# A change to a kernel

A Trainium2 kernel in Tile. Each change is traced through the code before it is run; then its result is given, and at the end why.

## The inputs

From the reference program:

~~~python
D_MODEL = 2048
BATCH = 1
SEQ = 256
DEPTH = 1
N_HEADS = 16
HEAD_DIM = 128
ATT_WIDTH = N_HEADS * HEAD_DIM
MOBA_BLOCK = 256
MOBA_TOPK = 3
QUERY_CHUNK = 32
LRU_WIDTH = D_MODEL
LRU_BLOCKS = 16
LRU_BLOCK_W = LRU_WIDTH // LRU_BLOCKS
CONV_WIDTH = 4
LRU_C = 8.0
D_FF = int(math.ceil(8 * D_MODEL / 3 / 256)) * 256
IN_COLS = 3 * ATT_WIDTH + 2 * LRU_WIDTH + 2 * D_MODEL
SPLIT_POINTS = (ATT_WIDTH, 2 * ATT_WIDTH, 3 * ATT_WIDTH,
                3 * ATT_WIDTH + LRU_WIDTH, 3 * ATT_WIDTH + 2 * LRU_WIDTH,
                3 * ATT_WIDTH + 2 * LRU_WIDTH + D_MODEL)
EPS = 1e-6
NEG_INF = -1e30
kernel_name = "moba_rglru_gated_hybrid"
_drawn_inputs = setup_inputs
def setup_inputs(seed: int = 0) -> dict:
    key = jax.random.key(seed)
    ks = jax.random.split(key, 20)
    L = DEPTH
    nrm = lambda k, shape, fan_in: jax.random.normal(k, shape, jnp.float32) * fan_in ** -0.5
    u = jax.random.uniform(ks[11], (L, LRU_WIDTH), jnp.float32, minval=0.9, maxval=0.999)
    a0 = u ** (1.0 / LRU_C)
    lam = jnp.log(a0) - jnp.log1p(-a0)
    return {
        "x": jax.random.normal(ks[0], (BATCH, SEQ, D_MODEL), jnp.float32),
        "norm1_w": 1.0 + 0.05 * jax.random.normal(ks[1], (L, D_MODEL), jnp.float32),
        "w_in": nrm(ks[2], (L, D_MODEL, IN_COLS), D_MODEL),
        "q_norm_w": 1.0 + 0.05 * jax.random.normal(ks[3], (L, HEAD_DIM), jnp.float32),
        "k_norm_w": 1.0 + 0.05 * jax.random.normal(ks[4], (L, HEAD_DIM), jnp.float32),
        "conv_w": nrm(ks[5], (L, CONV_WIDTH, LRU_WIDTH), CONV_WIDTH),
        "conv_b": 0.01 * jax.random.normal(ks[6], (L, LRU_WIDTH), jnp.float32),
        "w_rg_a": nrm(ks[7], (L, LRU_BLOCKS, LRU_BLOCK_W, LRU_BLOCK_W), LRU_BLOCK_W),
        "b_rg_a": 0.01 * jax.random.normal(ks[8], (L, LRU_WIDTH), jnp.float32),
        "w_rg_x": nrm(ks[9], (L, LRU_BLOCKS, LRU_BLOCK_W, LRU_BLOCK_W), LRU_BLOCK_W),
        "b_rg_x": 0.01 * jax.random.normal(ks[10], (L, LRU_WIDTH), jnp.float32),
        "lru_lambda": lam,
        "w_proj_attn": nrm(ks[12], (L, ATT_WIDTH, D_MODEL), ATT_WIDTH),
        "w_proj_lru": nrm(ks[13], (L, LRU_WIDTH, D_MODEL), LRU_WIDTH),
        "w_out": nrm(ks[14], (L, D_MODEL, D_MODEL), D_MODEL),
        "norm2_w": 1.0 + 0.05 * jax.random.normal(ks[15], (L, D_MODEL), jnp.float32),
        "w_ffn_gate": nrm(ks[16], (L, D_MODEL, D_FF), D_MODEL),
        "w_ffn_up": nrm(ks[17], (L, D_MODEL, D_FF), D_MODEL),
        "w_ffn_down": nrm(ks[18], (L, D_FF, D_MODEL), D_FF),
    }
def setup_inputs(seed=0):
    import zlib
    import numpy as np
    out = dict(_drawn_inputs(seed))
    spreads = {}
    factors = {'q_norm_w': 7.271, 'k_norm_w': 7.168, 'conv_b': 3.803, 'b_rg_a': 64.0, 'b_rg_x': 64.0}
    for name, (base, spread) in spreads.items():
        noise = np.random.default_rng([zlib.crc32(name.encode()), seed]).standard_normal(out[name].shape)
        drawn = base * np.exp(spread * noise) if base else spread * noise
        out[name] = __import__('jax').numpy.asarray(drawn.astype(out[name].dtype))
    for name, factor in factors.items():
        out[name] = (out[name] * factor).astype(out[name].dtype)
    return out
~~~

## The kernel

This version passes the check below.

~~~python
import math
from contextlib import ExitStack
import numpy as np
import concourse.bass as bass
import concourse.tile as tile
from concourse import mybir
from concourse._compat import with_exitstack
F32 = mybir.dt.float32
F32R = mybir.dt.float32r
AF = mybir.ActivationFunctionType
OP = mybir.AluOpType
AX = mybir.AxisListType
P = 128
D = 2048
T = 256
H = 16
HD = 128
DFF = 5632
EPS = 1e-6
CB = 512
KT = 4
NB = D // CB
NF = DFF // CB
SCALE = HD ** -0.5
MASKED = 1e30
V_N1, V_N2, V_CW, V_CB, V_BA, V_BX, V_LAM = 0, 16, 32, 96, 112, 128, 144
V_QN, V_KN = 160, 161
NV = 162
@with_exitstack
def layer(ctx: ExitStack, tc: tile.TileContext, x, xT, vecs, w_in, w_rg_a, w_rg_x,
          w_pa, w_pl, w_out, w_g, w_u, w_d, out):
    nc = tc.nc
    pe, act, dve, pool, sync = nc.tensor, nc.scalar, nc.vector, nc.gpsimd, nc.sync
    const = ctx.enter_context(tc.tile_pool(name="const", bufs=1))
    wp = ctx.enter_context(tc.tile_pool(name="wp", bufs=1))
    arena = ctx.enter_context(tc.tile_pool(name="arena", bufs=1))
    tmp = ctx.enter_context(tc.tile_pool(name="tmp", bufs=1))
    small = ctx.enter_context(tc.tile_pool(name="small", bufs=2))
    dram = ctx.enter_context(tc.tile_pool(name="dram", bufs=1, space=bass.MemoryType.DRAM))
    psum = ctx.enter_context(tc.tile_pool(name="psum", bufs=2, space=bass.MemoryType.PSUM))
    ctx.enter_context(tc.manual_schedule())
    x_rows = x.rearrange("(h p) n -> p h n", p=P)
    xT_rows = xT.rearrange("(k p) t -> p k t", p=P)
    out_rows = out.rearrange("(k p) t -> p k t", p=P)
    pieces = []
    def block_pieces(w, col, nk):
        for k in range(0, nk, KT):
            pieces.append((w, k, col))
    plan = []
    def block(kind, j, w, col, nk):
        plan.append((kind, j, len(pieces), nk // KT))
        block_pieces(w, col, nk)
    for b in range(NB):
        for n, kind in enumerate("qkv"):
            block(kind, b, w_in, n * D + b * CB, D // P)
    for j in range(NB):
        block("ga", j, w_in, 5 * D + j * CB, D // P)
    for j in range(NB):
        block("pa", j, w_pa, j * CB, D // P)
    for b in range(NB):
        block("xr", b, w_in, 3 * D + b * CB, D // P)
        block("yr", b, w_in, 4 * D + b * CB, D // P)
    for jj in range(0, NB, 2):
        for j in (jj, jj + 1):
            block("gl", j, w_in, 6 * D + j * CB, D // P)
        for j in (jj, jj + 1):
            block("pl", j, w_pl, j * CB, D // P)
    for j in range(NB):
        block("wo", j, w_out, j * CB, D // P)
    for j in range(NF):
        block("fg", j, w_g, j * CB, D // P)
        block("fu", j, w_u, j * CB, D // P)
    for j in range(NB):
        block("fd", j, w_d, j * CB, DFF // P)
    raw, parts = {}, {}
    def load(n):
        if n >= len(pieces):
            return
        w, k, c = pieces[n]
        raw[n] = wp.tile([P, KT, CB], F32, name="w_raw", bufs=3)
        src = w[k * P:(k + KT) * P, c:c + CB].rearrange("(k p) n -> p k n", p=P)
        return src if n == 0 else sync.dma_start(raw[n], src)
    def halves_of(r, hi, lo):
        act.activation(hi, r, AF.Copy)
        dve.tensor_tensor(lo, r, hi.bitcast(F32), op=OP.subtract)
    def split(n, step=2):
        if n >= len(pieces):
            return
        parts[n] = []
        for s in range(2):
            r = raw[n][:, 2 * s:2 * s + 2, :]
            hi = wp.tile([P, 2, CB], F32R, name="w_hi", bufs=4)
            lo = wp.tile([P, 2, CB], F32R, name="w_lo", bufs=4)
            parts[n].append((hi, lo))
            if step == 2:
                halves_of(r, hi, lo)
        if step == 2:
            del raw[n]
    vec = const.tile([P, NV], F32, name="vec")
    sync.dma_start(vec, vecs)
    def v(base, k=0):
        return vec[:, base + k:base + k + 1]
    def act_block(tag, name):
        return arena.tile([P, 2, KT, T], F32R, name=name, tag=tag)
    hT = [act_block(f"h{c}", "hT") for c in range(NB)]
    xc = [tmp.tile([P, KT, T], F32, name="xc", tag=f"t{c}") for c in range(NB)]
    def load_x(c):
        sync.dma_start(xc[c], xT_rows[:, c * KT:(c + 1) * KT, :])
    def scaled_part(dst, src, base, c, k):
        s = v(base, c * KT + k)
        act.activation(dst[:, 0, k, :], src[:, k, :], AF.Copy, scale=s)
        dve.scalar_tensor_tensor(dst[:, 1, k, :], src[:, k, :], s, dst[:, 0, k, :].bitcast(F32),
                                 op0=OP.mult, op1=OP.subtract)
    def scaled_parts(dst, src, base, c):
        for k in range(KT):
            scaled_part(dst, src, base, c, k)
    src0 = load(0)
    for k in range(KT):
        sync.dma_start(xc[0][:, k], xT_rows[:, k, :])
        sync.dma_start(raw[0][:, k], src0[:, k])
    load_x(1)
    load(1)
    load_x(2)
    load(2)
    load_x(3)
    split(0, 1)
    for k in range(KT):
        scaled_part(hT[0], xc[0], V_N1, 0, k)
        hi, lo = parts[0][k // 2]
        halves_of(raw[0][:, k], hi[:, k % 2], lo[:, k % 2])
    del raw[0]
    ones = const.tile([P, P], F32, name="ones")
    ident = const.tile([P, P], F32, name="ident")
    dist = const.tile([P, 3 * P], F32, name="dist")
    mhalf = const.tile([P, 16], F32, name="mhalf")
    pool.memset(ones, 1.0)
    pool.memset(mhalf, -0.5)
    pool.affine_select(ident, ones, pattern=[[-1, P]], base=0, channel_multiplier=1,
                       compare_op=OP.is_equal, fill=0.0)
    pool.iota(dist[:, :P], pattern=[[-1, P]], base=0, channel_multiplier=1,
              allow_small_or_imprecise_dtypes=True)
    pool.iota(dist[:, P:], pattern=[[-1, 2 * P]], base=P, channel_multiplier=1,
              allow_small_or_imprecise_dtypes=True)
    pool.affine_select(dist[:, :P], dist[:, :P], pattern=[[-1, P]], base=0, channel_multiplier=1,
                       compare_op=OP.is_ge, fill=MASKED)
    pool.affine_select(dist[:, P:], dist[:, P:], pattern=[[-1, 2 * P]], base=P, channel_multiplier=1,
                       compare_op=OP.is_ge, fill=MASKED)
    def rsqrt_mean(name, ss, n, width, where=small):
        r = where.tile([P, width], F32, name=name)
        pool.tensor_scalar(r, ss, 1.0 / n, EPS, op0=OP.mult, op1=OP.add)
        pool.tensor_tensor(r, r, mhalf[:, :width], op=OP.pow)
        return r
    st = {}
    def rows_of(r):
        box = const.tile([P, T], F32, name="rb")
        def on_pe():
            t = aux()
            for h in range(2):
                pe.transpose(t[:, h * P:(h + 1) * P], r[:, h:h + 1].to_broadcast([P, P]), ident)
            later(1, lambda: act.activation(box, t[:, :T], AF.Copy))
        later(1, on_pe, True)
        return box
    def first_norm():
        ss = const.tile([P, 2], F32, name="ss1")
        xh = []
        for h in range(2):
            t = arena.tile([P, D], F32, name="x_h", tag=f"m{8 + h}")
            sync.dma_start(t, x_rows[:, h, :])
            xh.append(t)
        def square(h):
            j = arena.tile([P, D], F32, name="x_sq", tag="m10")
            act.activation(j, xh[h], AF.Square, accum_out=ss[:, h:h + 1])
            if h == 1:
                st["rstd1"] = rsqrt_mean("rstd1", ss, D, 2, const)
                st["rb1"] = rows_of(st["rstd1"])
        later(2, lambda: square(0))
        later(3, lambda: square(1))
    cpos = const.tile([P, 16], F32, name="cpos")
    cneg = const.tile([P, 16], F32, name="cneg")
    def softplus_consts():
        lam = vec[:, V_LAM:V_LAM + 16]
        a, e, z, z2, q = (const.tile([P, 16], F32, name=f"sp{i}") for i in range(5))
        dve.tensor_scalar(a, lam, -1.0, None, op0=OP.mult)
        dve.tensor_tensor(e, a, lam, op=OP.max)
        act.activation(e, e, AF.Exp, scale=-1.0)
        dve.tensor_scalar(z, e, 2.0, None, op0=OP.add)
        dve.reciprocal(z, z)
        dve.tensor_tensor(z, z, e, op=OP.mult)
        dve.tensor_tensor(z2, z, z, op=OP.mult)
        dve.tensor_scalar(q, z2, 1.0 / 19, None, op0=OP.mult)
        for n in (17, 15, 13, 11, 9, 7, 5, 3):
            dve.scalar_tensor_tensor(q, q, 1.0 / n, z2, op0=OP.add, op1=OP.mult)
        dve.scalar_tensor_tensor(q, q, 1.0, z, op0=OP.add, op1=OP.mult)
        dve.tensor_scalar(a, a, 0.0, None, op0=OP.max)
        dve.scalar_tensor_tensor(a, q, 2.0, a, op0=OP.mult, op1=OP.add)
        dve.tensor_scalar(cpos, a, 8.0, None, op0=OP.mult)
        dve.tensor_scalar(cneg, a, -8.0, None, op0=OP.mult)
    tasks = []
    now = [0]
    order = [0]
    def later(delay, fn, on_pe=False):
        order[0] += 1
        tasks.append((now[0] + delay, order[0], on_pe, fn))
    def run_due():
        due = sorted(t for t in tasks if t[0] <= now[0] and not t[2])
        for t in due:
            tasks.remove(t)
            t[3]()
        due = sorted(t for t in tasks if t[0] <= now[0] and t[2])
        if due:
            tasks.remove(due[0])
            due[0][3]()
    def aux():
        return psum.tile([P, 2 * CB], F32, name="aux", tag="aux")
    def transposed(src):
        t = aux()
        tv = t.rearrange("p (k h t) -> p k h t", k=KT, h=2)
        for k in range(KT):
            for h in range(2):
                pe.transpose(tv[:, k, h, :], src[:, h, k * P:(k + 1) * P], ident)
        return t
    def parts_of(dst, src):
        halves_of(src, dst[:, 0], dst[:, 1])
    def half_tile(tag, name, pool_=None, **kw):
        return (pool_ or tmp).tile([P, 2, CB], F32, name=name, tag=tag, **kw)
    def rows(r):
        return r[:, None, :].to_broadcast([P, KT, T])
    def feat(t):
        return t.rearrange("p (k t) -> p k t", k=KT)
    def feat_tile(tag, name, pool_=None):
        return (pool_ or tmp).tile([P, KT, T], F32, name=name, tag=tag)
    attT, lruT, merged, h2T, mid = [], [], [], [], []
    heads = {}
    def qk_done(kind, b, acc):
        def evac():
            s = half_tile("t0" if kind == "q" else "t1", kind + "s")
            for h in range(2):
                act.activation(s[:, h], acc[:, h], AF.Copy, scale=st["rstd1"][:, h:h + 1])
            sq = half_tile("m8", "sq", arena)
            dve.tensor_tensor(sq, s, s, op=OP.mult)
            ss = small.tile([P, 8], F32, name="ss")
            dve.tensor_reduce(ss, sq.rearrange("p h (n d) -> p (h n) d", d=HD), axis=AX.X, op=OP.add)
            r = rsqrt_mean("rq", ss, HD, 8)
            def scale():
                sv = s.rearrange("p h (n d) -> p (h n) d", d=HD)
                dve.tensor_tensor(sv, sv, r[:, :, None].to_broadcast([P, 8, HD]), op=OP.mult)
                def on_pe():
                    t = transposed(s)
                    def after():
                        d = arena.tile([P, KT, T], F32, name=kind + "T", tag="m4" if kind == "q" else "m5")
                        act.activation(d.rearrange("p k t -> p (k t)"), t, AF.Copy,
                                       scale=v(V_QN if kind == "q" else V_KN))
                        heads[kind, b] = d
                        if kind == "k":
                            scores(b)
                    later(1, after)
                later(1, on_pe, True)
            later(1, scale)
        later(3 if kind == "q" and b == 0 else 1, evac)
    def v_done(b, acc):
        def evac():
            s = half_tile(f"m{9 + b % 2}", "vs", arena)
            for h in range(2):
                act.activation(s[:, h], acc[:, h], AF.Copy, scale=st["rstd1"][:, h:h + 1])
            heads["v", b] = s
        later(1, evac)
    def scores(b):
        box = {}
        def on_pe(pair):
            qT, kT = heads["q", b], heads["k", b]
            t = aux().rearrange("p (a n) -> p a n", a=2)
            for a in range(2):
                hd = 2 * pair + a
                pe.matmul(t[:, a, :P], qT[:, hd, :P], kT[:, hd, :P], start=True, stop=True)
                pe.matmul(t[:, a, P:3 * P], qT[:, hd, P:], kT[:, hd, :], start=True, stop=True,
                          skip_group_check=True)
            def after():
                if pair == 0:
                    box["z"] = arena.tile([P, KT, 3 * P], F32, name="z", tag="m6")
                z = box["z"]
                for a in range(2):
                    hd = 2 * pair + a
                    slope = 2.0 ** (-8.0 * (KT * b + hd + 1) / H)
                    dve.scalar_tensor_tensor(z[:, hd], dist, -slope / SCALE, t[:, a, :3 * P],
                                             op0=OP.mult, op1=OP.add)
                if pair == 1:
                    mx = small.tile([P, 2, KT], F32, name="mx")
                    dve.tensor_reduce(mx[:, 0], z[:, :, :P], axis=AX.X, op=OP.max)
                    dve.tensor_reduce(mx[:, 1], z[:, :, P:], axis=AX.X, op=OP.max)
                    dve.tensor_scalar(mx, mx, -SCALE, None, op0=OP.mult)
                    later(1, lambda: exps(z, mx))
            later(1, after)
        def exps(z, mx):
            sums = small.tile([P, 2, KT], F32, name="sums")
            for hd in range(KT):
                for h, sl in ((0, slice(0, P)), (1, slice(P, 3 * P))):
                    act.activation(z[:, hd, sl], z[:, hd, sl], AF.Exp, bias=mx[:, h, hd:hd + 1],
                                   scale=SCALE, accum_out=sums[:, h, hd:hd + 1])
            later(1, lambda: normal(z, sums))
        def normal(z, sums):
            dve.reciprocal(sums, sums)
            for hd in range(KT):
                for h, sl in ((0, slice(0, P)), (1, slice(P, 3 * P))):
                    dve.tensor_scalar(z[:, hd, sl], z[:, hd, sl], sums[:, h, hd:hd + 1], None, op0=OP.mult)
            later(1, lambda: turn(z, 0), True)
            later(1, lambda: turn(z, 1), True)
        def turn(z, pair):
            t = aux().rearrange("p (a n) -> p a n", a=2)
            for a in range(2):
                hd = 2 * pair + a
                pe.transpose(t[:, a, :P], z[:, hd, :P], ident)
                pe.transpose(t[:, a, P:2 * P], z[:, hd, P:2 * P], ident)
                pe.transpose(t[:, a, 2 * P:3 * P], z[:, hd, 2 * P:], ident)
            def after():
                if pair == 0:
                    box["pT"] = arena.tile([P, KT, 3 * P], F32, name="pT", tag="m7")
                act.activation(box["pT"][:, 2 * pair:2 * pair + 2], t[:, :, :3 * P], AF.Copy)
                if pair == 1:
                    later(0, values, True)
            later(1, after)
        def values():
            pT, vs = box["pT"], heads["v", b]
            t = aux()
            tv = t.rearrange("p (k t) -> p k t", k=KT)
            for hd in range(KT):
                c = slice(hd * HD, (hd + 1) * HD)
                pe.matmul(tv[:, hd, :], vs[:, 0, c], pT[:, hd, :T], start=True, stop=False,
                          skip_group_check=True)
                pe.matmul(tv[:, hd, P:], vs[:, 1, c], pT[:, hd, T:], start=False, stop=True,
                          skip_group_check=True)
            def after():
                d = act_block(f"m{b}", "attT")
                parts_of(d, tv)
                attT.append(d)
            later(1, after)
        later(1, lambda: on_pe(0), True)
        later(1, lambda: on_pe(1), True)
    sg = {}
    def gate_of(s, acc):
        dve.tensor_tensor(s, acc, rows(st["rb1"]), op=OP.mult)
        act.activation(s, s, AF.Sigmoid)
    def ga_done(j, acc):
        def evac():
            if j % 2 == 0:
                sg["pair"] = arena.tile([P, 2, KT, T], F32, name="s", tag=f"m{8 + j // 2}")
            sg[j] = sg["pair"][:, j % 2]
            gate_of(sg[j], acc)
        later(1, evac)
    def pa_done(j, acc):
        later(1, lambda: dve.tensor_tensor(sg[j], acc, sg[j], op=OP.mult))
    def gl_done(j, acc):
        def evac():
            sg["l", j] = feat_tile(f"t{j % 2}", "sl")
            gate_of(sg["l", j], acc)
        later(1, evac)
    def pl_done(j, acc):
        def evac():
            s = sg["l", j]
            dve.tensor_tensor(s, acc, s, op=OP.mult)
            dve.tensor_tensor(s, s, sg[j], op=OP.add)
            d = act_block(f"m{j}", "merged")
            parts_of(d, s)
            merged.append(d)
        later(1, evac)
    lru = {}
    def xr_done(b, acc):
        wg = tmp.tile([P, 2, KT, P], F32, name="wg", tag=f"t{b % 2}")
        for i, w in enumerate((w_rg_a, w_rg_x)):
            sync.dma_start(wg[:, i], w[KT * b:KT * b + KT].rearrange("n c d -> c n d"))
        def conv():
            xp = arena.tile([P, KT, T + 4], F32, name="xp", tag="m3")
            u = arena.tile([P, KT, T], F32, name="u", tag="m0")
            dve.memset(xp[:, :, 0:3], 0.0)
            dve.tensor_tensor(xp[:, :, 3:T + 3], acc, rows(st["rb1"]), op=OP.mult)
            for n in range(KT):
                f = KT * b + n
                dve.tensor_scalar(u[:, n], xp[:, n, 0:T], v(V_CW, f), v(V_CB, f), op0=OP.mult, op1=OP.add)
                for k in range(1, 4):
                    dve.scalar_tensor_tensor(u[:, n], xp[:, n, k:k + T], v(V_CW + 16 * k, f), u[:, n],
                                             op0=OP.mult, op1=OP.add)
            later(1, lambda: gate(0, u, wg), True)
            later(1, lambda: gate(1, u, wg), True)
        def gate(i, u, wg):
            t = aux()
            for n in range(KT):
                pe.matmul(t[:, n * T:(n + 1) * T], wg[:, i, n, :], u[:, n, :], start=True, stop=True,
                          skip_group_check=True)
            def after():
                if i == 0:
                    lru["g"] = arena.tile([P, 2, KT, T], F32, name="ri", tag="m1")
                g = lru["g"]
                for n in range(KT):
                    act.activation(g[:, i, n], t[:, n * T:(n + 1) * T], AF.Sigmoid,
                                   bias=v((V_BA, V_BX)[i], KT * b + n))
                if i == 1:
                    later(1, lambda: decay(u, g))
            later(1, after)
        def decay(u, g):
            at = arena.tile([P, 2, KT, T], F32, name="at", tag="m2")
            for n in range(KT):
                f = KT * b + n
                act.activation(at[:, 0, n], g[:, 0, n], AF.Exp, scale=cneg[:, f:f + 1])
                act.activation(at[:, 1, n], g[:, 0, n], AF.Tanh, scale=cpos[:, f:f + 1])
            later(1, lambda: factor(u, g, at))
        def factor(u, g, at):
            dve.tensor_tensor(g[:, 0], at[:, 0], at[:, 0], op=OP.mult)
            dve.scalar_tensor_tensor(at[:, 1], g[:, 0], 1.0, at[:, 1], op0=OP.add, op1=OP.mult)
            dve.tensor_tensor(u, u, g[:, 1], op=OP.mult)
            later(1, lambda: act.activation(at[:, 1], at[:, 1], AF.Sqrt))
            later(2, lambda: scan(u, at))
        def scan(u, at):
            dve.tensor_tensor(u, u, at[:, 1], op=OP.mult)
            hs = arena.tile([P, KT, T], F32, name="hs", tag="m10")
            for n in range(KT):
                dve.tensor_tensor_scan(hs[:, n], at[:, 0, n], u[:, n], 0.0, OP.mult, OP.add)
            lru["h", b] = hs
        later(1, conv)
    def yr_done(b, acc):
        def evac():
            s = feat_tile(f"t{2 + b % 2}", "yr")
            dve.tensor_tensor(s, acc, rows(st["rb1"]), op=OP.mult)
            act.activation(s, s, AF.Gelu_apprx_tanh)
            later(5, lambda: product(s))
        def product(s):
            dve.tensor_tensor(s, s, lru["h", b], op=OP.mult)
            d = act_block(f"m{4 + b}", "lruT")
            parts_of(d, s)
            lruT.append(d)
        later(1, evac)
    x1d = dram.tile([P, NB, KT, T], F32, name="x1d")
    def wo_done(j, acc):
        xb = feat_tile(f"t{j % 2}", "xb")
        sync.dma_start(xb, xT_rows[:, j * KT:(j + 1) * KT, :])
        def evac():
            dve.tensor_tensor(xb, acc, xb, op=OP.add)
            pool.dma_start(x1d[:, j], xb)
            d = act_block(f"h{j}", "h2T")
            scaled_parts(d, xb, V_N2, j)
            h2T.append(d)
            if j == 0:
                st["sq"] = feat_tile("t2", "sq")
                act.activation(st["sq"], xb, AF.Square)
            else:
                q = feat_tile("t3", "sqj")
                act.activation(q, xb, AF.Square)
                dve.tensor_tensor(st["sq"], st["sq"], q, op=OP.add)
            if j == NB - 1:
                norm2()
        later(1, evac)
    def norm2():
        sq = st["sq"]
        dve.tensor_tensor(sq[:, 0:2], sq[:, 0:2], sq[:, 2:4], op=OP.add)
        dve.tensor_tensor(sq[:, 0], sq[:, 0], sq[:, 1], op=OP.add)
        def sums():
            t = aux()
            for h in range(2):
                pe.matmul(t[:, h:h + 1], sq[:, 0, h * P:(h + 1) * P], ones[:, 0:1], start=True, stop=True,
                          skip_group_check=True)
            def after():
                ss = const.tile([P, 2], F32, name="ss2")
                act.activation(ss, t[:, 0:2], AF.Copy)
                st["rb2"] = rows_of(rsqrt_mean("rstd2", ss, D, 2, const))
            later(1, after)
        later(1, sums, True)
    ff = {}
    def fg_done(j, acc):
        def evac():
            g, s = feat_tile(f"t{j % 2}", "fg"), feat_tile("t2", "fs")
            dve.tensor_tensor(g, acc, rows(st["rb2"]), op=OP.mult)
            act.activation(s, g, AF.Sigmoid)
            def silu():
                dve.tensor_tensor(g, g, s, op=OP.mult)
                ff[j] = g
            later(1, silu)
        later(4 if j == 0 else 1, evac)
    def fu_done(j, acc):
        def evac():
            u = feat_tile("t3", "fu")
            dve.tensor_tensor(u, acc, rows(st["rb2"]), op=OP.mult)
            dve.tensor_tensor(u, u, ff[j], op=OP.mult)
            d = act_block(f"m{j}", "mid")
            parts_of(d, u)
            mid.append(d)
        later(3 if j == 0 else 1, evac)
    def fd_done(j, acc):
        xb = feat_tile(f"t{j % 2}", "x1")
        sync.dma_start(xb, x1d[:, j])
        def evac():
            dve.tensor_tensor(xb, acc, xb, op=OP.add)
            sync.dma_start(out_rows[:, j * KT:(j + 1) * KT], xb)
        if j < NB - 1:
            later(1, evac)
        else:
            ff["last"] = (xb, acc)
    def last_evac(f):
        xb, acc = ff["last"]
        dve.tensor_tensor(xb[:, f], acc[:, f], xb[:, f], op=OP.add)
        (sync, act)[f % 2].dma_start(out_rows[:, (NB - 1) * KT + f], xb[:, f])
    left = {"pa": attT, "pl": lruT, "wo": merged, "fg": h2T, "fu": h2T, "fd": mid}
    done = {"q": lambda b, a: qk_done("q", b, a), "k": lambda b, a: qk_done("k", b, a), "v": v_done,
            "ga": ga_done, "pa": pa_done, "xr": xr_done, "yr": yr_done, "gl": gl_done, "pl": pl_done,
            "wo": wo_done, "fg": fg_done, "fu": fu_done, "fd": fd_done}
    def tokens_first(acc, a, n, first, last):
        for k in range(KT):
            hi, lo = (p[:, k % 2, :] for p in parts[n][k // 2])
            for h in range(2):
                ah, al = (a[:, s, k, h * P:(h + 1) * P] for s in range(2))
                o = acc[:, h, :]
                pe.matmul(o, ah, hi, start=(first and k == 0), stop=False)
                pe.matmul(o, ah, lo, start=False, stop=False)
                pe.matmul(o, al, hi, start=False, stop=(last and k == KT - 1))
    def features_first(acc, a, n, first, last, order=None):
        for k, f in order or [(k, f) for k in range(KT) for f in range(KT)]:
            hi, lo = (p[:, k % 2, f * P:(f + 1) * P] for p in parts[n][k // 2])
            ah, al = a[:, 0, k, :], a[:, 1, k, :]
            o = acc[:, f, :]
            pe.matmul(o, hi, ah, start=(first and k == 0 and f % 2 == 0), stop=False, skip_group_check=True)
            pe.matmul(o, hi, al, start=False, stop=False, skip_group_check=True)
            pe.matmul(o, lo, ah, start=False, stop=(last and k == KT - 1), skip_group_check=True)
    for kind, j, n0, count in plan:
        rows_first = kind in "qkv"
        acc = psum.tile([P, 2, CB] if rows_first else [P, KT, T], F32, name="acc", tag="acc")
        src = left.get(kind, hT)
        for i in range(count):
            n = n0 + i
            if n:
                load(n + 2)
            if 0 < n + 1 < NB:
                scaled_parts(hT[n + 1], xc[n + 1], V_N1, n + 1)
            split(n + 1)
            first, last = i == 0, i == count - 1
            if rows_first:
                tokens_first(acc, src[i], n, first, last)
            elif n < len(pieces) - 1:
                features_first(acc, src[i], n, first, last)
            else:
                done[kind](j, acc)
                for f in range(KT):
                    features_first(acc, src[i], n, first, last, [(k, f) for k in range(KT)])
                    last_evac(f)
                break
            del parts[n]
            if n == 1:
                first_norm()
            if n == 48:
                softplus_consts()
            if last:
                done[kind](j, acc)
            run_due()
            now[0] += 1
    while tasks:
        run_due()
        now[0] += 1
_INS = ["x", "xT", "vecs", "w_in", "w_rg_a", "w_rg_x", "w_proj_attn", "w_proj_lru", "w_out",
        "w_ffn_gate", "w_ffn_up", "w_ffn_down"]
def kernel(**inputs):
    import concourse.bacc as bacc
    from concourse.bass_utils import run_bass_kernel_spmd
    a = {k: np.asarray(v) for k, v in inputs.items()}
    def cols(v):
        return v.reshape(-1, P).T
    given = {
        "x": a["x"][0],
        "xT": a["x"][0].T,
        "vecs": np.concatenate(
            [cols(a["norm1_w"][0]), cols(a["norm2_w"][0])]
            + [cols(a["conv_w"][0, k]) for k in range(4)]
            + [cols(a[k][0]) for k in ("conv_b", "b_rg_a", "b_rg_x", "lru_lambda", "q_norm_w", "k_norm_w")],
            axis=1),
    }
    for k in _INS[3:]:
        given[k] = a[k][0]
    nc = bacc.Bacc("TRN2", target_bir_lowering=False, num_devices=1)
    arrays, args = {}, []
    for name in _INS:
        arr = np.ascontiguousarray(given[name])
        arrays[f"in_{name}"] = arr
        args.append(nc.dram_tensor(f"in_{name}", arr.shape, mybir.dt.from_np(arr.dtype), kind="ExternalInput").ap())
    args.append(nc.dram_tensor("out_0", (D, T), F32, kind="ExternalOutput").ap())
    with tile.TileContext(nc) as tc:
        layer(tc, *args)
    r = run_bass_kernel_spmd(nc, [arrays], core_ids=[0])
    return np.ascontiguousarray(r.results[0]["out_0"].T).reshape(1, T, D)
~~~

## The check

Each version is built for the chip and then run in the instruction-level simulator with its race detector on. The run must end, and the outputs must be finite and agree with the reference within bounds. A version can fail by a data race, a semaphore race, a deadlock, NaN or inf, wrong values, a read of memory that it has not written, or a refusal by the build. The simulator fills memory that was never written with NaN and refuses most reads of bytes that still belong to an earlier tile. Tile gives a tile its slot at its first write; tiles of one tag take their slots in the order in which the code first writes them, while other ready work may be reordered; a deadlock over slots is found when the kernel is built.

## Change 1, to the kernel above

~~~diff
--- before.py
+++ after.py
@@ -60,11 +60,9 @@
     for b in range(NB):
         block("xr", b, w_in, 3 * D + b * CB, D // P)
         block("yr", b, w_in, 4 * D + b * CB, D // P)
-    for jj in range(0, NB, 2):
-        for j in (jj, jj + 1):
-            block("gl", j, w_in, 6 * D + j * CB, D // P)
-        for j in (jj, jj + 1):
-            block("pl", j, w_pl, j * CB, D // P)
+        block("gl", b, w_in, 6 * D + b * CB, D // P)
+    for j in range(NB):
+        block("pl", j, w_pl, j * CB, D // P)
     for j in range(NB):
         block("wo", j, w_out, j * CB, D // P)
     for j in range(NF):
@@ -96,6 +94,9 @@
                 halves_of(r, hi, lo)
         if step == 2:
             del raw[n]
+    first = const.tile([P, 1], F32, name="first")
+    dve.memset(first, 1.0)
+    act.activation(first, first, AF.Copy, scale=first)
     vec = const.tile([P, NV], F32, name="vec")
     sync.dma_start(vec, vecs)
     def v(base, k=0):
@@ -160,21 +161,32 @@
             later(1, lambda: act.activation(box, t[:, :T], AF.Copy))
         later(1, on_pe, True)
         return box
-    def first_norm():
-        ss = const.tile([P, 2], F32, name="ss1")
-        xh = []
-        for h in range(2):
-            t = arena.tile([P, D], F32, name="x_h", tag=f"m{8 + h}")
-            sync.dma_start(t, x_rows[:, h, :])
-            xh.append(t)
-        def square(h):
-            j = arena.tile([P, D], F32, name="x_sq", tag="m10")
-            act.activation(j, xh[h], AF.Square, accum_out=ss[:, h:h + 1])
-            if h == 1:
-                st["rstd1"] = rsqrt_mean("rstd1", ss, D, 2, const)
-                st["rb1"] = rows_of(st["rstd1"])
-        later(2, lambda: square(0))
-        later(3, lambda: square(1))
+    def square(c, src, tags, name):
+        if c == 0:
+            st["sq"] = feat_tile(tags[0], "sq", tags[2])
+            act.activation(st["sq"], src, AF.Square)
+        else:
+            q = feat_tile(tags[1], "sqj", tags[2])
+            act.activation(q, src, AF.Square)
+            dve.tensor_tensor(st["sq"], st["sq"], q, op=OP.add)
+        if c == NB - 1:
+            norm(name)
+    def norm(name):
+        sq = st["sq"]
+        dve.tensor_tensor(sq[:, 0:2], sq[:, 0:2], sq[:, 2:4], op=OP.add)
+        dve.tensor_tensor(sq[:, 0], sq[:, 0], sq[:, 1], op=OP.add)
+        def sums():
+            t = aux()
+            for h in range(2):
+                pe.matmul(t[:, h:h + 1], sq[:, 0, h * P:(h + 1) * P], ones[:, 0:1], start=True, stop=True,
+                          skip_group_check=True)
+            def after():
+                ss = const.tile([P, 2], F32, name="ss" + name)
+                act.activation(ss, t[:, 0:2], AF.Copy)
+                st["rstd" + name] = rsqrt_mean("rstd" + name, ss, D, 2, const)
+                st["rb" + name] = rows_of(st["rstd" + name])
+            later(1, after)
+        later(1, sums, True)
     cpos = const.tile([P, 16], F32, name="cpos")
     cneg = const.tile([P, 16], F32, name="cneg")
     def softplus_consts():
@@ -211,7 +223,7 @@
             tasks.remove(due[0])
             due[0][3]()
     def aux():
-        return psum.tile([P, 2 * CB], F32, name="aux", tag="aux")
+        return psum.tile([P, 2 * CB], F32, name="aux", tag="aux", bufs=1)
     def transposed(src):
         t = aux()
         tv = t.rearrange("p (k h t) -> p k h t", k=KT, h=2)
@@ -220,7 +232,15 @@
                 pe.transpose(tv[:, k, h, :], src[:, h, k * P:(k + 1) * P], ident)
         return t
     def parts_of(dst, src):
-        halves_of(src, dst[:, 0], dst[:, 1])
+        act.activation(dst[:, 0], src, AF.Copy)
+        later(1, lambda: dve.tensor_tensor(dst[:, 1], src, dst[:, 0].bitcast(F32), op=OP.subtract))
+    def gather(acc, dst, then):
+        def half(g):
+            d = dst[:, 2 * g:2 * g + 2]
+            act.activation(d, acc[g][:, :, 1, :], AF.Copy)
+            dve.tensor_tensor(d, acc[g][:, :, 0, :], d, op=OP.add)
+        later(0, lambda: half(0))
+        later(1, lambda: (half(1), then()))
     def half_tile(tag, name, pool_=None, **kw):
         return (pool_ or tmp).tile([P, 2, CB], F32, name=name, tag=tag, **kw)
     def rows(r):
@@ -336,51 +356,60 @@
         later(1, lambda: on_pe(0), True)
         later(1, lambda: on_pe(1), True)
     sg = {}
-    def gate_of(s, acc):
-        dve.tensor_tensor(s, acc, rows(st["rb1"]), op=OP.mult)
+    def gate_of(s):
+        dve.tensor_tensor(s, s, rows(st["rb1"]), op=OP.mult)
         act.activation(s, s, AF.Sigmoid)
     def ga_done(j, acc):
-        def evac():
-            if j % 2 == 0:
-                sg["pair"] = arena.tile([P, 2, KT, T], F32, name="s", tag=f"m{8 + j // 2}")
-            sg[j] = sg["pair"][:, j % 2]
-            gate_of(sg[j], acc)
-        later(1, evac)
+        if j % 2 == 0:
+            sg["pair"] = arena.tile([P, 2, KT, T], F32, name="s", tag=f"m{8 + j // 2}")
+        sg[j] = sg["pair"][:, j % 2]
+        gather(acc, sg[j], lambda: gate_of(sg[j]))
     def pa_done(j, acc):
-        later(1, lambda: dve.tensor_tensor(sg[j], acc, sg[j], op=OP.mult))
+        t = feat_tile(f"t{j % 2}", "pa")
+        gather(acc, t, lambda: dve.tensor_tensor(sg[j], t, sg[j], op=OP.mult))
     def gl_done(j, acc):
-        def evac():
-            sg["l", j] = feat_tile(f"t{j % 2}", "sl")
-            gate_of(sg["l", j], acc)
-        later(1, evac)
+        if j < 2:
+            s = (lru["u"], lru["h"])[j][:, 1]
+        else:
+            s = feat_tile(f"t{2 + j}", "sl")
+        sg["l", j] = s
+        gather(acc, s, lambda: gate_of(s))
     def pl_done(j, acc):
-        def evac():
-            s = sg["l", j]
-            dve.tensor_tensor(s, acc, s, op=OP.mult)
-            dve.tensor_tensor(s, s, sg[j], op=OP.add)
+        t = feat_tile(f"t{j % 2}", "pl")
+        def then():
+            dve.tensor_tensor(t, t, sg["l", j], op=OP.mult)
+            dve.tensor_tensor(t, t, sg[j], op=OP.add)
             d = act_block(f"m{j}", "merged")
-            parts_of(d, s)
+            parts_of(d, t)
             merged.append(d)
-        later(1, evac)
+        gather(acc, t, then)
     lru = {}
     def xr_done(b, acc):
         wg = tmp.tile([P, 2, KT, P], F32, name="wg", tag=f"t{b % 2}")
         for i, w in enumerate((w_rg_a, w_rg_x)):
             sync.dma_start(wg[:, i], w[KT * b:KT * b + KT].rearrange("n c d -> c n d"))
-        def conv():
-            xp = arena.tile([P, KT, T + 4], F32, name="xp", tag="m3")
-            u = arena.tile([P, KT, T], F32, name="u", tag="m0")
-            dve.memset(xp[:, :, 0:3], 0.0)
-            dve.tensor_tensor(xp[:, :, 3:T + 3], acc, rows(st["rb1"]), op=OP.mult)
-            for n in range(KT):
+        if b == 0:
+            lru["u"] = arena.tile([P, 2, KT, T], F32, name="u", tag="m0")
+            lru["h"] = arena.tile([P, 2, KT, T], F32, name="hs", tag="m10")
+        u, hs = lru["u"][:, 0], lru["h"][:, 0]
+        xp = arena.tile([P, KT, T + 4], F32, name="xp", tag="m3")
+        dve.memset(xp[:, :, 0:3], 0.0)
+        xv = xp[:, :, 3:T + 3]
+        def scaled():
+            dve.tensor_tensor(xv, xv, rows(st["rb1"]), op=OP.mult)
+            later(1, lambda: conv(0))
+            later(2, lambda: conv(1))
+        def conv(g):
+            for n in (2 * g, 2 * g + 1):
                 f = KT * b + n
                 dve.tensor_scalar(u[:, n], xp[:, n, 0:T], v(V_CW, f), v(V_CB, f), op0=OP.mult, op1=OP.add)
                 for k in range(1, 4):
                     dve.scalar_tensor_tensor(u[:, n], xp[:, n, k:k + T], v(V_CW + 16 * k, f), u[:, n],
                                              op0=OP.mult, op1=OP.add)
-            later(1, lambda: gate(0, u, wg), True)
-            later(1, lambda: gate(1, u, wg), True)
-        def gate(i, u, wg):
+            if g == 1:
+                later(1, lambda: gate(0), True)
+                later(1, lambda: gate(1), True)
+        def gate(i):
             t = aux()
             for n in range(KT):
                 pe.matmul(t[:, n * T:(n + 1) * T], wg[:, i, n, :], u[:, n, :], start=True, stop=True,
@@ -393,108 +422,89 @@
                     act.activation(g[:, i, n], t[:, n * T:(n + 1) * T], AF.Sigmoid,
                                    bias=v((V_BA, V_BX)[i], KT * b + n))
                 if i == 1:
-                    later(1, lambda: decay(u, g))
+                    later(1, lambda: decay(g))
             later(1, after)
-        def decay(u, g):
+        def decay(g):
             at = arena.tile([P, 2, KT, T], F32, name="at", tag="m2")
             for n in range(KT):
                 f = KT * b + n
                 act.activation(at[:, 0, n], g[:, 0, n], AF.Exp, scale=cneg[:, f:f + 1])
                 act.activation(at[:, 1, n], g[:, 0, n], AF.Tanh, scale=cpos[:, f:f + 1])
-            later(1, lambda: factor(u, g, at))
-        def factor(u, g, at):
+            later(1, lambda: factor(g, at))
+        def factor(g, at):
             dve.tensor_tensor(g[:, 0], at[:, 0], at[:, 0], op=OP.mult)
             dve.scalar_tensor_tensor(at[:, 1], g[:, 0], 1.0, at[:, 1], op0=OP.add, op1=OP.mult)
             dve.tensor_tensor(u, u, g[:, 1], op=OP.mult)
             later(1, lambda: act.activation(at[:, 1], at[:, 1], AF.Sqrt))
-            later(2, lambda: scan(u, at))
-        def scan(u, at):
+            later(2, lambda: scan(at))
+        def scan(at):
             dve.tensor_tensor(u, u, at[:, 1], op=OP.mult)
-            hs = arena.tile([P, KT, T], F32, name="hs", tag="m10")
             for n in range(KT):
                 dve.tensor_tensor_scan(hs[:, n], at[:, 0, n], u[:, n], 0.0, OP.mult, OP.add)
-            lru["h", b] = hs
-        later(1, conv)
+        gather(acc, xv, scaled)
     def yr_done(b, acc):
-        def evac():
-            s = feat_tile(f"t{2 + b % 2}", "yr")
-            dve.tensor_tensor(s, acc, rows(st["rb1"]), op=OP.mult)
+        s = feat_tile(f"t{2 + b % 2}", "yr")
+        def then():
+            dve.tensor_tensor(s, s, rows(st["rb1"]), op=OP.mult)
             act.activation(s, s, AF.Gelu_apprx_tanh)
-            later(5, lambda: product(s))
-        def product(s):
-            dve.tensor_tensor(s, s, lru["h", b], op=OP.mult)
+            later(6, product)
+        def product():
+            dve.tensor_tensor(s, s, lru["h"][:, 0], op=OP.mult)
             d = act_block(f"m{4 + b}", "lruT")
             parts_of(d, s)
             lruT.append(d)
-        later(1, evac)
+        gather(acc, s, then)
     x1d = dram.tile([P, NB, KT, T], F32, name="x1d")
+    res = {}
+    def residual(j, src):
+        res[j] = feat_tile(f"t{j % 2}", "xb")
+        sync.dma_start(res[j], src)
+    def add(xb, acc, f):
+        for s in (1, 0):
+            dve.tensor_tensor(xb[:, f], acc[f.start // 2][:, f.start % 2:(f.stop - 1) % 2 + 1, s, :],
+                              xb[:, f], op=OP.add)
     def wo_done(j, acc):
-        xb = feat_tile(f"t{j % 2}", "xb")
-        sync.dma_start(xb, xT_rows[:, j * KT:(j + 1) * KT, :])
-        def evac():
-            dve.tensor_tensor(xb, acc, xb, op=OP.add)
+        xb = res[j]
+        def then():
+            add(xb, acc, slice(2, 4))
             pool.dma_start(x1d[:, j], xb)
             d = act_block(f"h{j}", "h2T")
             scaled_parts(d, xb, V_N2, j)
             h2T.append(d)
-            if j == 0:
-                st["sq"] = feat_tile("t2", "sq")
-                act.activation(st["sq"], xb, AF.Square)
-            else:
-                q = feat_tile("t3", "sqj")
-                act.activation(q, xb, AF.Square)
-                dve.tensor_tensor(st["sq"], st["sq"], q, op=OP.add)
-            if j == NB - 1:
-                norm2()
-        later(1, evac)
-    def norm2():
-        sq = st["sq"]
-        dve.tensor_tensor(sq[:, 0:2], sq[:, 0:2], sq[:, 2:4], op=OP.add)
-        dve.tensor_tensor(sq[:, 0], sq[:, 0], sq[:, 1], op=OP.add)
-        def sums():
-            t = aux()
-            for h in range(2):
-                pe.matmul(t[:, h:h + 1], sq[:, 0, h * P:(h + 1) * P], ones[:, 0:1], start=True, stop=True,
-                          skip_group_check=True)
-            def after():
-                ss = const.tile([P, 2], F32, name="ss2")
-                act.activation(ss, t[:, 0:2], AF.Copy)
-                st["rb2"] = rows_of(rsqrt_mean("rstd2", ss, D, 2, const))
-            later(1, after)
-        later(1, sums, True)
+            square(j, xb, ("t2", "t3", tmp), "2")
+        later(0, lambda: add(xb, acc, slice(0, 2)))
+        later(1, then)
     ff = {}
     def fg_done(j, acc):
-        def evac():
-            g, s = feat_tile(f"t{j % 2}", "fg"), feat_tile("t2", "fs")
-            dve.tensor_tensor(g, acc, rows(st["rb2"]), op=OP.mult)
+        g = feat_tile(f"t{j % 2}", "fg")
+        def scaled():
+            s = feat_tile("t2", "fs")
+            dve.tensor_tensor(g, g, rows(st["rb2"]), op=OP.mult)
             act.activation(s, g, AF.Sigmoid)
-            def silu():
-                dve.tensor_tensor(g, g, s, op=OP.mult)
-                ff[j] = g
-            later(1, silu)
-        later(4 if j == 0 else 1, evac)
+            later(1, lambda: silu(s))
+        def silu(s):
+            dve.tensor_tensor(g, g, s, op=OP.mult)
+            ff[j] = g
+        gather(acc, g, lambda: later(3 if j == 0 else 0, scaled))
     def fu_done(j, acc):
-        def evac():
-            u = feat_tile("t3", "fu")
-            dve.tensor_tensor(u, acc, rows(st["rb2"]), op=OP.mult)
+        u = feat_tile("t3", "fu")
+        def scaled():
+            dve.tensor_tensor(u, u, rows(st["rb2"]), op=OP.mult)
             dve.tensor_tensor(u, u, ff[j], op=OP.mult)
             d = act_block(f"m{j}", "mid")
             parts_of(d, u)
             mid.append(d)
-        later(3 if j == 0 else 1, evac)
+        gather(acc, u, lambda: later(2 if j == 0 else 0, scaled))
     def fd_done(j, acc):
-        xb = feat_tile(f"t{j % 2}", "x1")
-        sync.dma_start(xb, x1d[:, j])
-        def evac():
-            dve.tensor_tensor(xb, acc, xb, op=OP.add)
+        xb = res[j]
+        def then():
+            add(xb, acc, slice(2, 4))
             sync.dma_start(out_rows[:, j * KT:(j + 1) * KT], xb)
-        if j < NB - 1:
-            later(1, evac)
-        else:
-            ff["last"] = (xb, acc)
-    def last_evac(f):
-        xb, acc = ff["last"]
-        dve.tensor_tensor(xb[:, f], acc[:, f], xb[:, f], op=OP.add)
+        later(0, lambda: add(xb, acc, slice(0, 2)))
+        later(1, then)
+    def last_evac(acc, f):
+        xb = res[NB - 1]
+        add(xb, acc, slice(f, f + 1))
         (sync, act)[f % 2].dma_start(out_rows[:, (NB - 1) * KT + f], xb[:, f])
     left = {"pa": attT, "pl": lruT, "wo": merged, "fg": h2T, "fu": h2T, "fd": mid}
     done = {"q": lambda b, a: qk_done("q", b, a), "k": lambda b, a: qk_done("k", b, a), "v": v_done,
@@ -509,17 +519,21 @@
                 pe.matmul(o, ah, hi, start=(first and k == 0), stop=False)
                 pe.matmul(o, ah, lo, start=False, stop=False)
                 pe.matmul(o, al, hi, start=False, stop=(last and k == KT - 1))
-    def features_first(acc, a, n, first, last, order=None):
-        for k, f in order or [(k, f) for k in range(KT) for f in range(KT)]:
-            hi, lo = (p[:, k % 2, f * P:(f + 1) * P] for p in parts[n][k // 2])
-            ah, al = a[:, 0, k, :], a[:, 1, k, :]
-            o = acc[:, f, :]
-            pe.matmul(o, hi, ah, start=(first and k == 0 and f % 2 == 0), stop=False, skip_group_check=True)
-            pe.matmul(o, hi, al, start=False, stop=False, skip_group_check=True)
-            pe.matmul(o, lo, ah, start=False, stop=(last and k == KT - 1), skip_group_check=True)
+    def features_first(acc, a, n, first, last, fs=range(KT)):
+        for g in range(2):
+            mine = [(k, f) for k in range(KT) for f in fs if f // 2 == g]
+            for k, f in mine:
+                hi, lo = (p[:, k % 2, f * P:(f + 1) * P] for p in parts[n][k // 2])
+                o = acc[g][:, f % 2]
+                start, stop = first and k == 0, last and k == KT - 1
+                pe.matmul(o, hi, a[:, :, k, :], start=start, stop=False, skip_group_check=True)
+                pe.matmul(o[:, 0, :], lo, a[:, 0, k, :], start=False, stop=stop, skip_group_check=True)
     for kind, j, n0, count in plan:
         rows_first = kind in "qkv"
-        acc = psum.tile([P, 2, CB] if rows_first else [P, KT, T], F32, name="acc", tag="acc")
+        if rows_first:
+            acc = psum.tile([P, 2, CB], F32, name="acc", tag="acc", bufs=3)
+        else:
+            acc = [psum.tile([P, 2, 2, T], F32, name="acc", tag="acc", bufs=3) for g in range(2)]
         src = left.get(kind, hT)
         for i in range(count):
             n = n0 + i
@@ -529,19 +543,22 @@
                 scaled_parts(hT[n + 1], xc[n + 1], V_N1, n + 1)
             split(n + 1)
             first, last = i == 0, i == count - 1
+            if i == count - 2 and kind == "wo":
+                residual(j, xT_rows[:, j * KT:(j + 1) * KT, :])
+            if i == count - 2 and kind == "fd":
+                residual(j, x1d[:, j])
             if rows_first:
                 tokens_first(acc, src[i], n, first, last)
             elif n < len(pieces) - 1:
                 features_first(acc, src[i], n, first, last)
             else:
-                done[kind](j, acc)
                 for f in range(KT):
-                    features_first(acc, src[i], n, first, last, [(k, f) for k in range(KT)])
-                    last_evac(f)
+                    features_first(acc, src[i], n, first, last, [f])
+                    last_evac(acc, f)
                 break
             del parts[n]
-            if n == 1:
-                first_norm()
+            if n < NB:
+                square(n, xc[n], ("m8", "m9", arena), "1")
             if n == 48:
                 softplus_consts()
             if last:
~~~

### Trace

**Step 1. The hunks, in order.**
- Plan: the "gl" blocks move into the xr/yr loop, and "pl" becomes one run of four blocks.
- `first`: a const [P,1] tile, a DVE memset, an ACT copy.
- `first_norm` is replaced by `square`/`norm`, on tags m8/m9 (norm 1) or t2/t3 (norm 2), with names `ss1/ss2`, `rstd`, `rb`.
- `aux` goes to `bufs=1` and `acc` to `bufs=3`.
- `parts_of`: the low half is put off by `later(1, ...)`.
- `gather`: evacuates the two acc tiles in two steps.
- pa/gl/pl: new tags. `gl` 0 and 1 live in `lru["u"][:, 1]` and `lru["h"][:, 1]`.
- xr/yr: u (m0) and hs (m10) become persistent, and product moves to `later(6, ...)`.
- wo/fd: residual loads one piece before the block's last, with two-step adds.
- `features_first`: acc[g] is [P,2,2,T], with one N=512 matmul and one N=256 matmul.

**Step 2. PSUM space and banks.** acc is 3 × 4 KiB and aux is 4 KiB, together 16 KiB, exactly 8 banks. `o = acc[g][:, f % 2]` is 2 × 256 fp32, one whole bank. `start` is set once per f at k = 0, so each bank is cleared by its own group. The Trainium skill's PSUM page says `first_mm` clears the whole bank, and no other group shares it. Column half 0 holds hi·ah + lo·ah and half 1 holds hi·al; `gather` adds the halves. The sum is right. Each DVE operation has one PSUM input.

**Step 3. Clock.** `now[0]` equals n at every `run_due()`, which comes after the matmuls of piece n. Pieces: qkv 0–47, ga 48–63, pa 64–79, xr/yr/gl for b at 80+12b to 91+12b, pl 128–143, wo 144–159, fg/fu 160–247, fd 248–291.

**Step 4. acc slots.** Do two tiles per block fit in three slots? Block A takes s0, s1. Block B's acc[0] takes s2, and its acc[1] needs s0, whose reader `later(0, lambda: half(0))` is issued at A's last piece, before B's first matmul. s1 is read at the next run_due, before block C. From qkv: q3 and k3 are evacuated at 40 and 44, so ga0 finds two slots, and v3 is read at 48. This closes.

**Step 5. norm 1.** `square` runs at n = 0..3, and norm at 3. PE sums come at 4, `rstd1` at 5, the transpose at 6, the rb1 copy at 7. q0's evac is at 6, after 5. m8 is reused by "sq" at 6, after the sums at 4. This is in order.

**Step 6. aux with one slot.** Every reader except one runs at the step after its PE task, before that step's PE task. The exception is `parts_of(d, tv)`, whose subtract reads aux one step later still. Would a PE task slip between? Relative to 12b: turns at 17 and 18; the next q transpose (due 18) at 19; `values` (due 19) at 20; high half at 21, low half at 22. The next k transpose is due at 22 and PE tasks go after the others, so nothing writes aux at 21. For b = 3, values is at 55 and the halves at 56 and 57, with no rival. No slot cycle here.

**Step 7. xr/yr chain, b = 0.** xr is done at 83: half 0 at 83; half 1 and scaling at 84; conv at 85 and 86; gates at 87 and 88; sigmoids end at 89; decay 90; factor 91; sqrt 92; scan 93. yr is done at 87: half 1 and Gelu at 88; product at 88 + 6 = 94, after scan. The high half is written at 94 and the low half at 95. The next user of t2 is at 111. Tag order holds, and hs is read before the next scan at 105.

**Step 8. Are deferred low halves written before their first matmul?**
- attT[3]: low half at 57, first use 67. Fine.
- merged[3]: pl 3 done at 143, `then` at 144, low half at 145, first use 147. Fine.
- mid[10]: fu done at 247, then 248, scaled 249, low half 250, used at 258. Fine.
- lruT[3]: yr 3 covers 120–123, so done at 123. `then` runs at 124, and `later(6, product)` is due at 130. At run_due(130) the high half is issued, `later(1, ...)` sets the subtract for 131, and `lruT.append(d)` happens at once. The pl block 0 covers 128–131, with i = 3 at n = 131 using `src[3]` = lruT[3].

In iteration 131 `features_first(acc, src[i], n, first, last)` precedes `run_due()`. `pe.matmul(o, hi, a[:, :, k, :], ...)` spans both halves, `a[:, 1]` included. The subtract writing `dst[:, 1]` is issued only afterwards. A dependency tracker can only order that write after the read, so no semaphore repairs it.

**Step 9. What those bytes hold.** lruT[3] is on m7, 8 KiB per partition; its low half is bytes 4096–8191. The earlier m7 tile is `pT`, [P,4,384] fp32, 6144 bytes. So k = 0 and k = 1 of the low half read bytes last written as pT, and k = 2, 3 read bytes nobody has written. The slot does belong to lruT[3], since the high half was its first write. No cycle arises: pT's last reader was at 55.

**Step 10. Remaining places.** m0: merged[0] is written at 132, after `sg["l", 0]` is read in the same `then`, and the last scan is at 129. m1, m2 and m3 were last read at 127, 129 and 122. fg 0: scaled at 167, rb2 written at 164. fu 0: scaled at 170, ff[0] set at 168. Later fu: scaled at 177 against silu at 174. fd residual: t0 is loaded at 257, and fg 10's last read is at 249. `add` with slice(3,4) gives acc[1][:, 1:2], which is correct. h2T[3] is complete at 160 and used at 163.

**Step 11. Weighing.** The one fault found is certain on every schedule, since it lies in program order: the n = 131 matmul reads the low half of lruT[3] before any instruction has written it. The first read touches old pT bytes, which the simulator refuses; NaN could follow only if that read were let through. The forecast is a read of unwritten or foreign tile memory.

Verdict before the run: it reads memory that it has not written, or goes out of bounds (chance of passing: 4 in 100).

### Result

The version read memory that it had not written, or went out of bounds.

~~~text
RuntimeError: Attempt to read data for sbuf tensor lruT_6213 (id: 792) accessed memory that's potentially conflicting with
  - pT_2597 (line 336, id: 378)
~~~

## Trying a fix

Step 8 found this fault, and step 9 its bytes: `lruT_6213` is `lruT[3]` on m7, whose low half is unwritten at piece 131, and `pT_2597` is the m7 tile before it. Only `product` leaves no spare step, so it alone must write both halves at 130.

~~~diff
--- before.py
+++ after.py
@@ -452,5 +452,5 @@
             dve.tensor_tensor(s, s, lru["h"][:, 0], op=OP.mult)
             d = act_block(f"m{4 + b}", "lruT")
-            parts_of(d, s)
+            halves_of(s, d[:, 0], d[:, 1])
             lruT.append(d)
         gather(acc, s, then)
~~~

Both halves of `lruT[3]` are now issued at 130, before the matmuls of piece 131. `later(6, product)` stays, so the scan at 129 still comes first; a delay of 5 would put `product` ahead of it. No tile, tag or byte of space is added. The first run stopped here, so a fault in pl, wo or the last blocks could still be hidden, though recounting their steps shows none. Chance of passing: 90 in 100.

The patched version passed the check.

The run confirms both the fault and its cure: the low half of `lruT[3]` is now issued before its first reader (the patched version was not run on a chip). The fault that the forecast feared behind the first did not appear. The patch gives up the deferred subtract in all four `product` calls, though only b = 3 needs it early; a condition on b inside `product` would keep the other three.

## Why change 1 failed

The rule that decides the case is that a read issued before its write takes the older bytes, and Tile orders the write after the read. Here the read is issued first because, in the code's loop, the matmuls of a piece come before `run_due()`.

Before the change two things protected these lines. `parts_of` wrote both halves at once, and yr 3 covered pieces 108 to 111, so `later(5, ...)` gave 117, ahead of the first read at piece 123. By the code a chip would be harmed too: no wait can make the later subtract precede the matmul, which multiplies stale bytes into the sum (not run).

The trace in hindsight. Steps 8 and 9 decided it, and both hold: step 8 found the read ahead of its write, and step 9 predicted the foreign tile, since k = 0 and k = 1 of the low half overlap the 6144 bytes of `pT`. The patched version keeps the single aux slot and the three acc slots and passes, which bears out steps 4 and 6 in the checker for that version.

To carry over. When a write is put off by one scheduler step, recount for every block, and above all for the last of each chain, the step of that write against the first instruction that reads it, including whether the matmuls are issued before the deferred tasks of the same step.
